# A change to a kernel

A Trainium2 kernel in raw Bass. Each change is traced through the code before it is run; then its result is given, and at the end why.

## The inputs

From the reference program:

~~~python
D_MODEL = 1024
BATCH = 1
SEQ = 256
DEPTH = 1
MIX_WIDTH = D_MODEL
POOL_WIDTH = MIX_WIDTH // 2
POOL_WINDOWS = (2, 4, 8, 16)
N_POOL_GROUPS = len(POOL_WINDOWS)
POOL_GROUP_WIDTH = POOL_WIDTH // N_POOL_GROUPS
ATTN_WIDTH = MIX_WIDTH - POOL_WIDTH
HEAD_DIM = 64
N_HEADS = ATTN_WIDTH // HEAD_DIM
IN_WIDTH = POOL_WIDTH + 3 * ATTN_WIDTH + N_HEADS
D_FF = 4 * D_MODEL
BLOCK_Q = 128
LN_EPS = 1e-5
NEG_INF = -1e30
ALPHA = float((2.0 * DEPTH) ** 0.25)
BETA = float((8.0 * DEPTH) ** -0.25)
DEPTH_2 = 2
N_MIXERS = 4
EPS = 1e-6
D_FF_2 = 2816
REL_BUCKETS = 32
REL_MAX_DIST = 2048
REL_HEADS = 8
A_HEADS = 8
A_HEAD_DIM = D_MODEL // A_HEADS
IDX_HEADS = 8
IDX_DIM = 64
TOPK_MAX = 256
Q_BLOCK = 128
A_SPLITS = (D_MODEL, 2 * D_MODEL, 3 * D_MODEL,
            3 * D_MODEL + IDX_HEADS * IDX_DIM,
            3 * D_MODEL + IDX_HEADS * IDX_DIM + IDX_DIM)
A_IN = 3 * D_MODEL + IDX_HEADS * IDX_DIM + IDX_DIM + IDX_HEADS
B_CHUNK = 128
B_HALF = 3 * D_MODEL
B_GROUPS = 8
def setup_inputs(seed=0):
    out = dict(first_inputs(seed))
    for name, value in second_inputs(seed + 1).items():
        if name != "x":
            out[name + "_2"] = value
    return out
def setup_inputs(seed=0):
    import zlib
    import numpy as np
    out = dict(_drawn_inputs(seed))
    spreads = {}
    factors = {'b_b_in_2': 3.995, 'b_ln_g_2': 3.398, 'b_ln_b_2': 8.0, 'b_b_sp_2': 3.303}
    for name, (base, spread) in spreads.items():
        noise = np.random.default_rng([zlib.crc32(name.encode()), seed]).standard_normal(out[name].shape)
        drawn = base * np.exp(spread * noise) if base else spread * noise
        out[name] = __import__('jax').numpy.asarray(drawn.astype(out[name].dtype))
    for name, factor in factors.items():
        out[name] = (out[name] * factor).astype(out[name].dtype)
    return out
~~~

## The kernel

This version passes the check below. Parts that the changes do not touch are left out, as marked.

~~~python
from collections import namedtuple
from contextlib import ExitStack
import numpy as np
import concourse.bass as bass
from concourse import mybir
F32 = mybir.dt.float32
F32R = mybir.dt.float32r
ACT = mybir.ActivationFunctionType
ALU = mybir.AluOpType
AX_X = mybir.AxisListType.X
P = 128
SEQ = 256
TT = SEQ // P
D = 1024
KD = D // P
N = 512
# ... lines 17 to 22 left out
HEADS = 8
# ... lines 24 to 32 left out
BUCKETS, MAX_DIST = 32, 2048
# ... lines 34 to 61 left out
def spread(ap, dims):
    return bass.AP(tensor=ap.tensor, offset=ap.offset, ap=[ap.ap[0]] + dims)
Fused = namedtuple("Fused", "chunks tiles rows s lead start up down gated")
Unit = namedtuple("Unit", "kind m i last to factor wait")
# ... lines 66 to 74 left out
def build(nc, dr):
    with ExitStack() as ctx:
# ... lines 77 to 90 left out
        xt = sb("xt", [P, 2, KD, SEQ], F32R)
# ... lines 92 to 96 left out
        bspb = sb("bspb", [P, 8, P])
        reg = sb("reg", [P, 7168])
        idr = sb("idr", [P, P], F32R)
        idf = sb("idf", [P, P])
        causal = sb("causal", [P, P])
        st = sb("st", [P, 264])
        acc = ctx.enter_context(nc.psum_tensor("acc", [P, 4, N], F32))
        mm = ctx.enter_context(nc.psum_tensor("mm", [P, 2, N], F32))
        tp = ctx.enter_context(nc.psum_tensor("tp", [P, 2, N], F32))
        SQ, RSTD, VAR, MV, BN, WI, PSC, BF, LRSTD = 0, 2, 4, 6, 10, 82, 106, 110, 166
        GAIN, BU = 192, 240
# ... lines 108 to 115 left out
        hi_done, lo_done, slab_used = sem("hi_done"), sem("lo_done"), sem("slab_used")
        const_loaded, half_set, idr_ready = sem("const_loaded"), sem("half_set"), sem("idr_ready")
# ... lines 118 to 127 left out
        FUSED = "unit_ready crossed evac scaled gate_ready hid_ready hi_ready ht_ready acc_ready"
        PROJ = "unit_ready evac"
# ... lines 130 to 142 left out
        at = [0]
        def slabs(n):
            at[0] += n
            return dict(first=at[0] - n, count=n)
        w_in = stage("w_in", PROJ, **slabs(9))
        gates = stage("gates", "z_ready abs_ready exp_ready ln_ready cf_ready nc_hi nc_ready cq_ready rows_ready rows_copied")
        pool = stage("pool", "d_ready d_copied y_ready hi_ready xt_ready")
        att1 = stage("att1", ATT)
        w_out = stage("w_out", "acc_ready", **slabs(4))
        l0 = stage("l0", LAYER)
        mlp = stage("mlp", "unit_ready crossed evac hid_ready hi_ready ht_ready acc_ready", **slabs(4 * (DFF1 // 512)))
# ... lines 154 to 158 left out
        a_out = stage("a_out", "acc_ready", **slabs(4))
# ... lines 160 to 165 left out
        SLABS = at[0]
# ... lines 167 to 173 left out
        def unit_list(stg, parts):
            out, m, ready = [], stg.first, 0
            for kind, dest, step, factor in parts:
                for i in range(1 if kind == "wide" else 2):
                    last = kind == "wide" or i == 1
                    ready += not last
                    out.append(Unit(
                        kind=kind, m=m, i=i, last=last, to=None if dest is None else dest + i * step,
                        factor=factor,
                        wait=(slab_used, m + (1 if kind == "wide" else 2)) if last
                        else (stg.unit_ready, ready)))
                m += 1 if kind == "wide" else 2
            assert m == stg.end
            return out
        IN_UNITS = unit_list(w_in, [("tokens", V1, N, None), ("wide", 0, 0, None), ("turned", QT1, N, DH1 ** -0.5),
                                    ("turned", KT1, N, None), ("tokens", U1, N, None)])
        A_UNITS = unit_list(a_in, [("tokens", V2, D, None), ("wide", 0, 0, None), ("turned", None, 0, None),
                                   ("turned", QT2, N, None), ("turned", QT2 + D, N, None),
                                   ("turned", KT2, N, None), ("turned", KT2 + D, N, None),
                                   ("tokens", V2 + N, D, None)])
# ... lines 194 to 199 stand in the diff
        GROUPS = [(t, hh) for t in range(TT) for hh in range(2)]
        ptf, att = hlf[:, 0, :], hlf[:, 1, :]
        nc_hi, nc_lo = ht[0:HEADS, 0, 1, 2, :], ht[0:HEADS, 0, 1, 3, :]
        def scores_of(g):
            pair = acc[:, 2 * (g % 2):2 * (g % 2) + 2, :].rearrange("p b (i n) -> p (b i) n", i=2)
            return pair[:, :, 0:P * (GROUPS[g][0] + 1)]
        forget = acc[:, :, :].rearrange("p b (i n) -> p (b i) n", i=2)
        forget_tile1 = vec[:, :, :].rearrange("p r (i n) -> p (r i) n", n=SEQ)
        def half_of(head):
            return 64 * (head % 4 // 2), (2 * (head // 4) + head % 2) * SEQ
# ... lines 210 to 217 left out
        def acc_done(eng, src, ready, last):
            if last:
                eng.wait_ge(slab_used, src.end)
            else:
                eng.wait_ge(src.acc_ready, ready)
        def unit_done(eng, stg, f, c, i):
            if i == 0:
                eng.wait_ge(stg.unit_ready, c + 1)
            else:
                eng.wait_ge(slab_used, f.up[c] + 2)
# ... lines 228 to 247 left out
        def slab_half(w, m, half):
            return w[:, m, half * D:(half + 1) * D]
# ... lines 250 to 273 left out
        def _(pq):
# ... lines 275 to 282 left out
            def power(n, value, eps, t, ready, base=0, to=LRSTD):
                pq.wait_ge(ready, base + t + 1)
                steps[0] += 1
                nc.gpsimd.tensor_scalar(st[:, VAR + t:VAR + t + 1], st[:, value:value + 1], eps, None,
                                        ALU.add).then_inc(pool_step, 1)
                pq.wait_ge(pool_step, steps[0])
                nc.gpsimd.tensor_tensor(st[:, to + t:to + t + 1], st[:, VAR + t:VAR + t + 1],
# ... lines 290 to 295 left out
            pq.dma_start(causal[:, :], dr["causal"]).then_inc(const_loaded, 16)
            for place, name in ((reg[0:BUCKETS, BUCK:BUCK + DISTS], "buckets"),
                                (reg[0:BUCKETS, REL:REL + HEADS], "rel_table"),
                                (reg[:, POOLW:POOLW + 4 * P], "pool_w"),
                                (st[:, PSC:PSC + 4], "pool_scale"),
                                (st[0:HEADS, BF:BF + 1], "b_f"),
# ... lines 302 to 305 left out
            pq.wait_ge(gates.z_ready, 1)
# ... lines 307 to 309 left out
            pq.dma_start(dr["table"], reg[0:HEADS, TABLE:TABLE + DISTS]).then_inc(table_stored, 16)
# ... lines 311 to 322 left out
            pq.dma_start(tables, bass.AP(tensor=table.tensor, offset=table.offset,
                                         ap=[[0, P], [1, HEADS * DISTS]])).then_inc(tables_stored, 16)
            b_sp = dr["b_sp"]
            pq.dma_start(bspb[:, :, :].rearrange("p g n -> p (g n)"),
# ... lines 327 to 336 left out
            pq.dma_start(htf[:, :].rearrange("p (i n) -> p i n", i=HEADS),
                         bass.AP(tensor=tables.tensor, offset=tables.offset + P - 1,
                                 ap=[[HEADS * DISTS - 1, P], [DISTS, HEADS], [1, SEQ]]))\
# ... lines 340 to 376 left out
        def _(act):
            def hi(m):
                act.wait_ge(raw_loaded[m % RAW], 16 * (m // RAW + (m % RAW == 2)))
                if m >= RING:
                    act.wait_ge(slab_used, m - RING + 1)
                nc.scalar.activation(whi[:, m % RING, :], raw[:, m % RAW, :], ACT.Copy).then_inc(hi_done, 1)
            splits = Splits(hi, SLABS)
            def tp_to_xt(ready, g, k, t, done):
                act.wait_ge(ready, g + 1)
                nc.scalar.activation(xt[:, 0, k:k + 4, t * P:(t + 1) * P], by_head(tp[:, g % 2, :]),
                                     ACT.Copy).then_inc(done, 1)
            def xt_hi(n, g):
                j, t = n.order[g]
                act.wait_ge(n.tp_ready, n.groups + g + 1)
                to, src = xt[:, 0, 4 * j:4 * j + 4, t * P:(t + 1) * P], by_head(acc[:, 2 * t + j, :])
                if n.gain is None:
                    ins = nc.scalar.activation(to, src, ACT.Copy)
                else:
                    for k in range(4):
                        at = n.gain + 4 * j + k
# ... lines 397 to 418 left out
            def rb_copy(n):
                act.wait_ge(n.row_ready, n.rows + 1)
                nc.scalar.activation(rb[:, :], acc[:, 0, 0:SEQ], ACT.Copy).then_inc(n.rb_ready, 1)
            def fused(stg, f, n, gate):
                def crossed(c, i):
# ... lines 424 to 427 left out
                    nc.scalar.activation(halves_of(unit_buf(c, i)), pair[:, :, SEQ:N], ACT.Copy)\
                      .then_inc(stg.crossed, 1)
                def hidden_hi(c, i):
                    act.wait_ge(stg.hid_ready, 2 * c + i + 1)
                    if f.gated:
                        to, src = ht[:, c % 2, 0, i, :], unit_buf(c, i)[:, 0:SEQ]
                    else:
                        to = ht[:, c % 2, 0, 2 * i:2 * i + 2, :].rearrange("p q n -> p (q n)")
                        src = unit_buf(c, i)
                    nc.scalar.activation(to, src, ACT.Copy).then_inc(stg.hi_ready, 1)
# ... lines 438 to 468 left out
            def gelu_gate(c, i):
                for b in range(2):
                    act.wait_ge(mixb.scaled, 4 * c + 2 * i + b + 1)
                    x, at = unit_buf(c, i)[:, b * SEQ:(b + 1) * SEQ], BU + 4 * c + 2 * i + b
                    ins = nc.scalar.activation(x, x, ACT.Gelu_apprx_tanh, bias=st[:, at:at + 1])
                ins.then_inc(mixb.gate_ready, 1)
            def attention(a, tiles, base, end, between=None):
# ... lines 476 to 488 left out
                def turned(g):
                    if g >= 2:
                        act.wait_ge(a.pv_ready, g)
                    for kb in range(GROUPS[g][0] + 1):
                        n = key_blocks(g) + kb
                        act.wait_ge(a.tp_ready, n + 1)
                        nc.scalar.activation(ptf[:, place_of(g) + kb * N:place_of(g) + (kb + 1) * N],
                                             tp[:, n % 2, :], ACT.Copy).then_inc(a.pt_ready, 1)
# ... lines 497 to 530 left out
            for i, ks in enumerate(PIECES):
                act.wait_ge(piece_loaded[i], 32)
                nc.scalar.activation(x_part(0, ks), x_piece(ks), ACT.Copy).then_inc(x_hi, 1)
                nc.scalar.activation(w_piece(whi, ks), w_piece(raw, ks), ACT.Copy)\
                  .then_inc(hi_done if ks[-1] % 4 == 3 else piece_hi, 1)
            act.wait_ge(raw_loaded[2], 16)
            for b in range(2):
                nc.scalar.activation(slab_half(whi, 2, b), slab_half(raw, 2, b), ACT.Copy)\
# ... lines 539 to 542 left out
            nc.scalar.activation(idr[:, :], idf[:, :], ACT.Copy).then_inc(idr_ready, 1)
            for n, u in enumerate(IN_UNITS):
                if n == GATE_UNIT + 2:
                    z, e = reg[0:HEADS, GZ:GZ + SEQ], reg[0:HEADS, GE:GE + SEQ]
                    act.wait_ge(gates.z_ready, 1)
                    nc.scalar.activation(e, z, ACT.Abs).then_inc(gates.abs_ready, 1)
                    act.wait_ge(gates.abs_ready, 1)
                    nc.scalar.activation(e, e, ACT.Exp, scale=-1.0).then_inc(gates.exp_ready, 1)
                    act.wait_ge(gates.exp_ready, 1)
                    nc.scalar.activation(e, e, ACT.Ln, bias=1.0).then_inc(gates.ln_ready, 1)
                if n == GATE_UNIT + 3:
# ... lines 554 to 562 stand in the diff
                    act.wait_ge(pool.y_ready, g // 2 + 1)
                    nc.scalar.activation(xt[:, 0, g, :], mm[:, g // 2, g % 2 * SEQ:(g % 2 + 1) * SEQ], ACT.Copy,
                                         scale=st[:, PSC + g:PSC + g + 1]).then_inc(pool.hi_ready, 1)
            attention(att1, WIDTH // P, WIDTH // P, w_in.end, pooled)
            norm(n0, squares=False)
            fused(mlp, f_mlp, None, lambda c, i: None)
            norm(n1)
            fused(ffa, f_ffa, n1, silu_gate(ffa))
            norm(n2)
            def relus(g):
# ... lines 573 to 590 left out
            for n, u in enumerate(B_UNITS):
# ... lines 592 to 594 left out
                v = reg[:, u.to:u.to + N]
# ... lines 596 to 602 left out
            for j, to, done in ((0, VAR + 1, first_sum), (1, SQ + 1, n7.sq_ready)):
                act.wait_ge(n7.sum_ready, n7.groups + j + 3)
                nc.scalar.activation(reg[:, JUNK + j * N:JUNK + (j + 1) * N], h[:, 1, j * N:(j + 1) * N], ACT.Square,
                                     scale=D ** -0.5, accum_out=st[:, to:to + 1]).then_inc(done, 1)
# ... lines 607 to 609 left out
            nc.scalar.activation(x, x, ACT.Copy, scale=st[:, RSTD + 1:RSTD + 2]).then_inc(xn_ready_act, 1)
        @block.vector
        def _(dve):
            steps = [0]
            def step(ins):
# ... lines 615 to 622 left out
            def half(t, j):
# ... lines 624 to 632 left out
            def layer_sum(src, t, j):
                acc_done(dve, src, (2 if src is w_out else 1) + t, (t, j) == (1, 1))
                step(nc.vector.scalar_tensor_tensor(half(t, j), half(t, j), ALPHA, acc[:, 2 * t + j, :],
                                                    ALU.mult, ALU.add))
                step(nc.vector.bn_stats(st[:, BN + 6 * j:BN + 6 * j + 6], half(t, j)))
# ... lines 638 to 640 left out
            def layer_rest(l, n, t, v):
# ... lines 642 to 644 left out
                for j in range(2):
                    step(nc.vector.scalar_tensor_tensor(half(t, j), half(t, j), st[:, MV + 2 * t:MV + 2 * t + 1],
                                                        vec_of(v, N, j * N), ALU.subtract, ALU.mult))
                dve.wait_ge(l.rstd_ready, t + 1)
                for j in range(2):
                    ins = nc.vector.scalar_tensor_tensor(
                        half(t, j), half(t, j), st[:, LRSTD + t:LRSTD + t + 1], vec_of(v + 1, N, j * N),
                        ALU.mult, ALU.add)
                    ins.then_inc(n.sum_ready, 1)
            def rms(n, t, v):
# ... lines 655 to 657 left out
                for j in range(2):
                    nc.vector.scalar_tensor_tensor(xn_tile(t)[:, j * N:(j + 1) * N], half(t, j),
                                                   st[:, RSTD + t:RSTD + t + 1], vec_of(v, N, j * N),
                                                   ALU.mult, ALU.mult).then_inc(xn_ready, 1)
            def add_acc(n, src, g, factor, ready, last):
                j, t = n.order[g]
                acc_done(dve, src, ready, last)
                nc.vector.scalar_tensor_tensor(half(t, j), acc[:, 2 * t + j, :],
                                               st[:, RSTD + t:RSTD + t + 1] if factor is None else factor, half(t, j),
                                               ALU.mult, ALU.add).then_inc(n.sum_ready, 1)
            def xt_lo(n, g):
                j, t = n.order[g]
                dve.wait_ge(n.hi_ready, n.groups + g + 1)
                place = slice(4 * j, 4 * j + 4), slice(t * P, (t + 1) * P)
                to, hi = xt[:, 1, place[0], place[1]], xt[:, 0, place[0], place[1]]
                src = by_head(acc[:, 2 * t + j, :])
                if n.gain is None:
                    ins = nc.vector.tensor_tensor(to, src, hi, ALU.subtract)
                else:
                    for k in range(4):
                        at = n.gain + 4 * j + k
                        ins = nc.vector.scalar_tensor_tensor(to[:, k, :], src[:, k, :], st[:, at:at + 1],
# ... lines 680 to 703 left out
            def fused(stg, f, n, unit):
                def taken(c, i):
                    dve.wait_ge(stg.crossed, 2 * c + i + 1)
                    pair = pair_of(stg, i)
                    nc.vector.tensor_tensor(halves_of(unit_buf(c, i)), pair[:, :, 0:SEQ],
                                            halves_of(unit_buf(c, i)), ALU.add).then_inc(stg.evac, 1)
# ... lines 710 to 714 left out
                def hidden_lo(c, i):
                    dve.wait_ge(stg.hi_ready, 2 * c + i + 1)
                    if f.gated:
                        x = unit_buf(c, i)[:, 0:SEQ]
                        hi, to = ht[:, c % 2, 0, i, :], ht[:, c % 2, 1, i, :]
                    else:
                        x = unit_buf(c, i)
                        hi, to = (ht[:, c % 2, part, 2 * i:2 * i + 2, :].rearrange("p q n -> p (q n)")
                                  for part in range(2))
                    nc.vector.tensor_tensor(to, x, hi, ALU.subtract).then_inc(stg.ht_ready, 1)
# ... lines 725 to 787 left out
            def normalize_v(c, t):
# ... lines 789 to 799 left out
                step(nc.vector.scalar_tensor_tensor(x, x, st[:, MV + 2 * t:MV + 2 * t + 1], gain,
                                                    ALU.subtract, ALU.mult))
                nc.vector.scalar_tensor_tensor(x, x, st[:, LRSTD + t:LRSTD + t + 1], shift, ALU.mult, ALU.add)\
                  .then_inc(vln.done, 1)
            def attention(a, width, tiles, base, end, post, between, filler):
                def maxima(g):
                    t, hh = GROUPS[g]
# ... lines 807 to 812 left out
                    step(nc.vector.tensor_reduce(mx, s, AX_X, ALU.max))
                    if a is att1:
                        cq = st[:, CQ + 8 * t + 4 * hh:CQ + 8 * t + 4 * hh + 4]
                        step(nc.vector.tensor_tensor(mx, mx, cq, ALU.add))
# ... lines 817 to 819 left out
                def scaled(g):
                    dve.wait_ge(a.pv_ready, g + 1)
                    r = RS + 4 * g
                    step(nc.vector.reciprocal(st[:, REC:REC + 4], st[:, r:r + 4]))
                    if g == 2:
                        dve.wait_ge(a.xtp_ready, tiles // 4)
                    hh = GROUPS[g][1]
                    nc.vector.tensor_tensor(by_head(att[:, hh * 4 * width:(hh + 1) * 4 * width]),
                                            by_head(mm[:, g % 2, 0:4 * width]),
                                            spread(st[:, REC:REC + 4], [[1, 4], [0, width]]), ALU.mult)\
# ... lines 830 to 834 left out
                if a is att1:
                    maxima(0)
                    maxima(1)
                    evacuate(w_in, len(IN_UNITS) - 2, IN_UNITS[-2])
# ... lines 839 to 868 left out
            def evacuate(stg, n, u):
                dve.wait_ge(*u.wait)
                if u.kind == "wide" and stg is w_in:
                    nc.vector.tensor_scalar(reg[0:HEADS, GZ:GZ + SEQ], mm[0:HEADS, n % 2, 0:SEQ],
                                            st[0:HEADS, BF:BF + 1], None, ALU.add).then_inc(gates.z_ready, 1)
                    return
                if u.kind == "wide":
                    dve.wait_ge(n2.rb_ready, n2.rows + 1)
                    nc.vector.tensor_copy(reg[64:64 + HEADS, SEL:SEL + SEQ], mm[64:64 + HEADS, n % 2, 0:SEQ])\
                      .then_inc(idx.wi_copied, 1)
                    for half in range(2):
                        ins = nc.vector.tensor_tensor(reg[64 * half:64 * half + 64, KI:KI + SEQ],
# ... lines 881 to 884 left out
                to = hid[:, u.i * N:(u.i + 1) * N] if queries else reg[:, u.to:u.to + N]
                if stg is a_in and u.kind == "tokens":
                    if n < 2:
                        dve.wait_ge(n2.rstd_ready, n2.tiles + u.i + 1)
                    ins = nc.vector.tensor_scalar(to, mm[:, n % 2, :], st[:, RSTD + u.i:RSTD + u.i + 1], None,
                                                  ALU.mult)
                elif stg is a_in:
                    ins = nc.vector.tensor_tensor(halves_of(to), halves_of(mm[:, n % 2, :]),
                                                  spread(rb[:, :], [[0, 2], [1, SEQ]]), ALU.mult)
                elif u.factor is None:
                    ins = nc.vector.tensor_copy(to, mm[:, n % 2, :])
                else:
                    ins = nc.vector.tensor_scalar(to, mm[:, n % 2, :], u.factor, None, ALU.mult)
                ins.then_inc(stg.evac, 1)
                if stg is a_in and n == GATE_UNIT + 1:
                    dve.wait_ge(idx.wi_turned, 1)
                    for t in range(TT):
                        step(nc.vector.tensor_scalar(st[:, WI + 8 * t:WI + 8 * t + 8], tp[:, 0, 8 * t:8 * t + 8],
                                                     st[:, RSTD + t:RSTD + t + 1], HEADS ** -0.5,
# ... lines 904 to 923 left out
            step(nc.vector.memset(reg[0:HEADS, ONES:ONES + SEQ], 1.0))
            for n, u in enumerate(IN_UNITS[:-2]):
                splits.upto(u.m + (3 if n < 2 else 4))
                if n == GATE_UNIT:
                    dve.wait_ge(small_loaded, 7 * 16)
                evacuate(w_in, n, u)
                if n > 0 and n != GATE_UNIT + 2:
                    splits.upto(u.m + RING - 1)
                if n == GATE_UNIT + 2:
                    z, e = reg[0:HEADS, GZ:GZ + SEQ], reg[0:HEADS, GE:GE + SEQ]
                    cf = reg[0:HEADS, CF:CF + SEQ]
                    dve.wait_ge(gates.ln_ready, 1)
                    step(nc.vector.scalar_tensor_tensor(z, z, 0.0, e, ALU.min, ALU.subtract))
                    step(nc.vector.tensor_tensor_scan(cf, reg[0:HEADS, ONES:ONES + SEQ], z, 0.0,
                                                      ALU.mult, ALU.add))
                    nc.vector.tensor_scalar(reg[0:HEADS, NCF:NCF + SEQ], cf, -1.0, None, ALU.mult)\
                      .then_inc(gates.cf_ready, 1)
                    dve.wait_ge(gates.nc_hi, 1)
                    nc.vector.tensor_tensor(nc_lo, reg[0:HEADS, NCF:NCF + SEQ], nc_hi, ALU.subtract)\
                      .then_inc(gates.nc_ready, 1)
# ... lines 944 to 960 stand in the diff
                step(nc.vector.tensor_tensor(s, s, rows[:, 4 * hh:4 * hh + 4, :], ALU.add))
            def pooled():
                evacuate(w_in, len(IN_UNITS) - 1, IN_UNITS[-1])
                for p in range(2):
                    dve.wait_ge(pool.d_ready, p + 1)
                    nc.vector.tensor_copy(htf[:, p * N:(p + 1) * N], mm[:, p, :]).then_inc(pool.d_copied, 1)
                for g in range(4):
                    dve.wait_ge(pool.hi_ready, 2 * (g // 2) + 2)
                    nc.vector.scalar_tensor_tensor(xt[:, 1, g, :], mm[:, g // 2, g % 2 * SEQ:(g % 2 + 1) * SEQ],
# ... lines 970 to 976 left out
            attention(att1, DH1, WIDTH // P, WIDTH // P, w_in.end, forget_and_mask, pooled, first_sums)
# ... lines 978 to 987 left out
            def index(g):
                t, hh = GROUPS[g]
# ... lines 990 to 992 left out
                for i in range(4):
                    rel = hlf[:, g % 2, i * keys:(i + 1) * keys]
                    w = WI + 8 * t + 4 * hh + i
                    if hh == 0 and i == 0:
                        step(nc.vector.tensor_scalar(score, rel, st[:, w:w + 1], 0.0, ALU.mult, ALU.add))
                    elif i < 3:
                        step(nc.vector.scalar_tensor_tensor(score, rel, st[:, w:w + 1], score,
                                                            ALU.mult, ALU.add))
                    else:
                        nc.vector.scalar_tensor_tensor(score, rel, st[:, w:w + 1], score, ALU.mult, ALU.add)\
                          .then_inc(idx.rel_used, 1)
                        dve.wait_ge(idx.rel_used, g + 1)
            def select(t, part):
                keys = P * (t + 1)
                score, sel = reg[:, SCORE:SCORE + keys], reg[:, SEL + t * SEQ:SEL + t * SEQ + keys]
                if part == 0:
                    diagonal = reg[:, SCORE + keys - P:SCORE + keys]
                    step(nc.vector.tensor_tensor(diagonal, diagonal, causal[:, :], ALU.add))
                for r in range(TOPK // 16):
                    step(nc.vector.max(out=st[:, TOP:TOP + 8], in_=score))
                    step(nc.vector.match_replace(out=score, in_to_replace=st[:, TOP:TOP + 8],
# ... lines 1014 to 1016 left out
                step(nc.vector.tensor_scalar(sel, score, TAKEN / 2, MASKED, ALU.is_gt, ALU.mult))
                diagonal = reg[:, SEL + t * SEQ + keys - P:SEL + t * SEQ + keys]
                step(nc.vector.tensor_tensor(diagonal, diagonal, causal[:, :], ALU.add))
            for n, u in enumerate(A_UNITS[:-2]):
# ... lines 1021 to 1023 left out
                if n > 0:
                    splits.upto(u.m + (RING - (n in (GATE_UNIT, QI_UNIT - 1)) if n < LAST_A - 3 else 2))
# ... lines 1026 to 1030 left out
            def bias_and_select(g, s):
                t, hh = GROUPS[g]
                keys = P * (t + 1)
                bias = htf[:, :].rearrange("p (i n) -> p i n", i=HEADS)[:, 4 * hh:4 * hh + 4, SEQ - keys:SEQ]
                step(nc.vector.scalar_tensor_tensor(s, s, DH2 ** -0.5, bias, ALU.mult, ALU.add))
                sel = reg[:, SEL + t * SEQ:SEL + t * SEQ + keys]
                step(nc.vector.tensor_tensor(s, s, spread(sel, [[0, 4], [1, keys]]), ALU.add))
# ... lines 1038 to 1045 left out
            def stats(n):
                u = B_UNITS[n]
                dve.wait_ge(b_in.gelu_ready, n + 1)
                at = BN + 36 * u.i + 6 * (n // 2)
                return nc.vector.bn_stats(st[:, at:at + 6], reg[:, u.to:u.to + N])
            for n, u in enumerate(B_UNITS):
# ... lines 1052 to 1055 left out
                nc.vector.scalar_tensor_tensor(reg[:, u.to:u.to + N], mm[:, n % 2, :],
                                               st[:, RSTD + u.i:RSTD + u.i + 1],
                                               vec_of(4 + n // 4, N, (n // 2 % 2) * N), ALU.mult, ALU.add)\
# ... lines 1059 to 1062 left out
            step(stats(len(B_UNITS) - 1))
# ... lines 1064 to 1075 left out
            for j in range(2):
                add_acc(n7, ffd, 2 + j, None, 2, j == 1)
                dve.wait_ge(n7.sum_ready, n7.groups + 3 + j)
                if j == 0:
                    step(nc.vector.tensor_tensor(xn_tile(1)[:, 0:N], half(1, 0), vec_of(11, N, 0), ALU.mult))
                else:
                    nc.vector.tensor_tensor(xn_tile(1)[:, N:D], half(1, 1), vec_of(11, N, N), ALU.mult)\
# ... lines 1083 to 1087 left out
        def _(pe):
# ... lines 1089 to 1098 left out
            def row(m, k, half):
                return [w[:, m % RING, k * D + half * N:k * D + (half + 1) * N] for w in (whi, wlo)]
            def wide(m, k, start, n):
                return [w[:, m % RING, k * SEQ + start:k * SEQ + start + n] for w in (whi, wlo)]
            def token_part(bank, m, t, ks, ready=None, release=False):
                for k in ks:
                    if k % 4 == 0:
                        pe.wait_ge(lo_done, m + k // 4 + 1)
                    ins = product(mm[:, bank, :], x_tile(k, t), col(m + k // 4, k % 4), k == 0, k == KD - 1)
                    if release and k % 4 == 3:
                        ins.then_inc(slab_used, 1)
                if ready is not None:
# ... lines 1111 to 1117 stand in the diff
                    elif n - 2 == GATE_UNIT:
                        pe.wait_ge(gates.z_ready, 1)
                    else:
                        pe.wait_ge(stg.evac, n - 2)
                if u.kind == "tokens":
                    token_unit(n % 2, u.m, u.i, u.last, stg.unit_ready)
                elif u.kind == "turned":
                    for j in range(2):
                        if j == 1 and middle is not None:
                            middle()
                        for k in range(KD):
                            if k % 4 == 0:
                                pe.wait_ge(lo_done, u.m + k // 4 + 1)
                            ins = product(mm[:, n % 2, j * SEQ:(j + 1) * SEQ],
                                          col(u.m + k // 4, k % 4, (2 * u.i + j) * P, P), x_all(k),
# ... lines 1133 to 1138 stand in the diff
                    for k in range(KD):
                        if stg is w_in and k == 0:
                            pe.wait_ge(piece_lo, parts + 1)
                        elif k == (4 if stg is w_in else 0):
                            pe.wait_ge(lo_done, u.m + 1)
                        ins = product(mm[:, n % 2, 0:SEQ], wide(u.m, k, 0, P), x_all(k), k == 0, k == KD - 1)
                    ins.then_inc(slab_used, 1)
            def out_part(stg, t, j, half):
                n = stg.end - stg.first
                m = stg.first + j
                pe.wait_ge(lo_done, m + 1)
                for k in range(2):
                    ins = product(acc[:, 2 * t + half, :], x_tile(2 * j + k, t), row(m, k, half),
                                  j == 0 and k == 0, j == n - 1 and k == 1)
                return ins
            def out_slab(stg, t, j):
# ... lines 1155 to 1158 left out
                for k in range(2):
                    for half in range(2):
                        ins = product(acc[:, 2 * t + half, :], x_tile(2 * j + k, t), row(m, k, half),
                                      j == 0 and k == 0, j == n - 1 and k == 1)
                        if t == 0 and j == n - 1 and k == 1:
                            ins.then_inc(stg.acc_ready, 1)
                if t == 1:
                    ins.then_inc(slab_used, 1)
            def turn_group(n, g):
                j, t = n.order[g]
                pe.wait_ge(n.sum_ready, n.groups + g + 1)
                for k in range(4):
                    ins = nc.tensor.transpose(acc[:, 2 * t + j, k * P:(k + 1) * P],
                                              h[:, t, (4 * j + k) * P:(4 * j + k + 1) * P], idf[:, :])
                ins.then_inc(n.tp_ready, 1)
            def x_ready(n, j, t):
                pe.wait_ge(n.xt_ready, n.groups + n.order.index((j, t)) + 1)
            def turn_rstd(n):
                pe.wait_ge(n.rstd_ready, n.tiles + TT)
                for t in range(TT):
                    ins = nc.tensor.transpose(acc[:, 0, t * P:(t + 1) * P],
                                              spread(st[:, RSTD + t:RSTD + t + 1], [[0, P]]), idf[:, :])
                ins.then_inc(n.row_ready, 1)
            def token_pair(n, stg, units):
# ... lines 1183 to 1185 left out
                turn_group(n, 3)
# ... lines 1187 to 1189 left out
                token_part(0, u.m, 0, range(4, KD), stg.unit_ready)
                x_ready(n, 1, 1)
                token_part(1, u.m, 1, range(4, KD), release=True)
            def fused(stg, f, norm, following=None):
# ... lines 1194 to 1198 left out
                def across(out, m, at, ks):
                    def both_parts():
                        for k in ks:
                            w = col(m + k // 4, k % 4, at, P)
                            ins = nc.tensor.matmul(halves_of(out), w[0], xt[:, :, k, :], start=k == 0,
                                                   stop=k == KD - 1)
                        return ins
                    def high_part():
                        for k in ks:
                            w = col(m + k // 4, k % 4, at, P)
# ... lines 1209 to 1216 left out
                def across_tile(out, m, at, t, ks=range(KD)):
                    tile = slice(t * P, (t + 1) * P)
                    both = halves_of(out)[:, :, tile]
                    for k in ks:
                        if k % 4 == 0:
                            pe.wait_ge(lo_done, m + k // 4 + 1)
                        w = col(m + k // 4, k % 4, at, P)
                        if k < KD - 1:
# ... lines 1225 to 1230 left out
                def up(c, i):
# ... lines 1232 to 1236 left out
                    for b in range(2):
                        for part in range(2):
                            ins = across(bank(i, b), f.up[c], at_of(i, b), range(4 * part, 4 * part + 4))
                            if i == 1 and b == 1:
                                ins.then_inc(slab_used, 1)
                    if i == 0:
                        ins.then_inc(stg.unit_ready, 1)
                def up_by_half():
# ... lines 1245 to 1247 left out
                    turn_group(norm, 3)
                    across(bank(0, 1), f.up[0], at_of(0, 1), range(4))
                    across(bank(1, 0), f.up[0], at_of(1, 0), range(4))
                    across(bank(1, 1), f.up[0], at_of(1, 1), range(4)).then_inc(slab_used, 1)
                    x_ready(norm, 1, 0)
                    x_ready(norm, 1, 1)
                    across(bank(0, 0), f.up[0], at_of(0, 0), range(4, KD))
                    across(bank(0, 1), f.up[0], at_of(0, 1), range(4, KD)).then_inc(stg.unit_ready, 1)
                    across(bank(1, 0), f.up[0], at_of(1, 0), range(4, KD))
                    across(bank(1, 1), f.up[0], at_of(1, 1), range(4, KD)).then_inc(slab_used, 1)
                def up_by_tile():
# ... lines 1259 to 1262 left out
                    turn_group(norm, 2)
                    across_tile(bank(1, 1), f.up[0], at_of(1, 1), 0)
                    turn_group(norm, 3)
# ... lines 1266 to 1272 left out
                    ins.then_inc(slab_used, 2)
                def down(c, q, t, half):
# ... lines 1275 to 1277 left out
                    return product(acc[:, 2 * t + half, :], [ht[:, c % 2, part, q, t * P:(t + 1) * P] for part in range(2)],
                                   row(m, q % 2, half), c == 0 and q == 0, c == last and q == f.tiles - 1)
                def downs(c, i):
                    for q in [i] if f.gated else [2 * i, 2 * i + 1]:
# ... lines 1282 to 1284 left out
                        if i == 1:
                            ins.then_inc(slab_used, 1)
                        if stg is mixb and q == 2 * i + (c == 0):
                            spatial(c + 1, i)
                def tail_by_half():
                    rest = [(c, q) for c in ((last - 1, last) if f.gated else (last,)) for q in range(f.tiles)]
                    for c, q in rest:
                        for t in range(TT):
                            ins = down(c, q, t, 0)
                            if (c, q) == rest[-1]:
                                ins.then_inc(stg.acc_ready, 1)
# ... lines 1296 to 1299 left out
                    ins.then_inc(stg.acc_ready, 1)
                    turn_group(following, 1)
                    for n, (c, q) in enumerate(rest):
# ... lines 1303 to 1305 left out
                        if q % 2 == 1:
                            ins.then_inc(slab_used, 1)
                def tail_by_tile():
# ... lines 1309 to 1312 left out
                    ins.then_inc(stg.acc_ready, 1)
                    for c, q in rest:
                        ins = down(c, q, 1, 0)
                    ins.then_inc(stg.acc_ready, 1)
                    for n, (c, q) in enumerate(rest):
# ... lines 1318 to 1320 left out
                        if q % 2 == 1:
                            ins.then_inc(slab_used, 1)
                def tail_at_end():
                    rest = [(c, q) for c in (last - 1, last) for q in range(f.tiles)]
                    for c, q in rest:
                        for half in range(2):
                            ins = down(c, q, 0, half)
                    ins.then_inc(stg.acc_ready, 1)
                    for c, q in rest:
                        ins = down(c, q, 1, 0)
                    ins.then_inc(stg.acc_ready, 1)
                    for c, q in rest:
                        ins = down(c, q, 1, 1)
                        if q % 2 == 1:
                            ins.then_inc(slab_used, 1)
# ... lines 1336 to 1347 left out
                by_half = following is not None and following.order is BY_HALF
# ... lines 1349 to 1359 left out
                elif following is None:
# ... lines 1361 to 1363 left out
            def attention(a, score, value, width, out, between, filler, following, v_ready):
                tiles = HEADS * width // P
                def scores(g):
                    t, hh = GROUPS[g]
                    if g >= 2:
                        pe.wait_ge(a.p_ready, g - 1)
                    for i in range(4):
                        ins = score(scores_of(g)[:, i, :], t, 4 * hh + i, P * (t + 1))
                    ins.then_inc(a.sc_ready, 1)
                def turn_probs(g):
                    t, hh = GROUPS[g]
# ... lines 1375 to 1386 left out
                def values(g):
                    t, hh = GROUPS[g]
# ... lines 1389 to 1392 left out
                    for i in range(4):
                        for kb in range(t + 1):
                            p = place_of(g) + kb * N + i * P
                            ins = nc.tensor.matmul(mm[:, g % 2, i * width:(i + 1) * width], ptf[:, p:p + P],
                                                   value(kb, 4 * hh + i), start=kb == 0, stop=kb == t)
# ... lines 1398 to 1411 left out
                if a is att1:
# ... lines 1413 to 1438 left out
                    out_part(out, 1, 2, 0)
                    out_part(out, 1, 3, 0).then_inc(out.acc_ready, 1)
                    turn_group(following, 0)
                    out_part(out, 1, 2, 1).then_inc(slab_used, 1)
                    turn_group(following, 1)
                    out_part(out, 1, 3, 1).then_inc(slab_used, 1)
# ... lines 1445 to 1454 left out
                filler(lambda: turn_att(0))
                turn_probs(2)
                pe.wait_ge(a.xt_ready, tiles // 4)
                out_slab(out, 0, 0)
                values(2)
                turn_probs(3)
                out_slab(out, 0, 1)
                values(3)
                out_slab(out, 0, 2)
# ... lines 1464 to 1481 stand in the diff
                pe.wait_ge(x_lo, i + 1)
                if ks[-1] % 4 == 3:
                    pe.wait_ge(lo_done, ks[-1] // 4 + 1)
                else:
                    parts += 1
                    pe.wait_ge(piece_lo, parts)
                for t in range(TT):
                    for k in ks:
                        ins = product(mm[:, t, :], x_tile(k, t), col(k // 4, k % 4), k == 0, k == KD - 1)
                    if t == 0 and ks[-1] == KD - 1:
# ... lines 1492 to 1508 stand in the diff
                    pe.wait_ge(w_in.evac, n - 2)
                token_part(n % 2, IN_UNITS[n].m, t, range(4 * part, 4 * part + 4),
                           w_in.unit_ready if (t, part) == (0, 1) else None, t == 1)
            pool_unit(0, 0)
            pe.wait_ge(small_loaded, 7 * 16)
            nc.tensor.matmul(tp[0:HEADS, 1, 0:DISTS], reg[0:BUCKETS, REL:REL + HEADS],
                             reg[0:BUCKETS, BUCK:BUCK + DISTS], start=True, stop=True).then_inc(table_ready, 1)
            pe.wait_ge(gates.cf_ready, 1)
            pe.wait_ge(const_loaded, 32)
            for t in range(TT):
                ins = nc.tensor.transpose(tp[:, 0, 8 * t:8 * t + 8], reg[0:HEADS, CF + t * P:CF + (t + 1) * P],
# ... lines 1520 to 1526 stand in the diff
                                        reg[r:r + 64, KT1 + c:KT1 + c + keys], start=True, stop=True)
            def pooled():
                pe.wait_ge(bands_loaded, 16)
                pe.wait_ge(w_in.evac, len(IN_UNITS) - 1)
                band = h[:, :, :].rearrange("p t d -> p (t d)")
                def banded(out, t, kind, g, first, last):
                    b = (4 * kind + g) * P
                    return nc.tensor.matmul(out, reg[:, U1 + t * N + g * P:U1 + t * N + (g + 1) * P],
                                            band[:, b:b + P], start=first, stop=last)
# ... lines 1536 to 1550 left out
            attention(att1, score1, lambda kb, head: reg[:, V1 + kb * N + head * DH1:
                                                         V1 + kb * N + (head + 1) * DH1],
                      DH1, w_out, pooled, None, n0, lambda g: None)
            pe.wait_ge(idr_ready, 1)
            fused(mlp, f_mlp, n0, n1)
            fused(ffa, f_ffa, n1, n2)
            def index_scores(g):
                t, hh = GROUPS[g]
# ... lines 1559 to 1563 left out
                for i in range(4):
                    head = 4 * hh + i
                    r, c = half_of(head)
# ... lines 1567 to 1572 left out
            for n, u in enumerate(A_UNITS[:-2]):
                if n >= 2:
                    project(a_in, n, u, (lambda: index_scores(0)) if n == QI_UNIT + 1 else None)
                if n == GATE_UNIT + 1:
                    pe.wait_ge(idx.wi_copied, 1)
                    for t in range(TT):
                        ins = nc.tensor.transpose(tp[:, 0, 8 * t:8 * t + 8],
                                                  reg[64:64 + HEADS, SEL + t * P:SEL + (t + 1) * P],
                                                  idf[64:64 + HEADS, 64:64 + HEADS])
# ... lines 1582 to 1586 left out
            def score2(out, t, head, keys):
                c = head * SEQ
                return nc.tensor.matmul(out, reg[:, QT2 + c + t * P:QT2 + c + (t + 1) * P],
                                        reg[:, KT2 + c:KT2 + c + keys], start=True, stop=True)
            def v_tile0():
                project(a_in, LAST_A - 1, A_UNITS[LAST_A - 1])
            def v_tile1(turn):
# ... lines 1594 to 1598 left out
                token_part(LAST_A % 2, u.m, u.i, range(4, KD), release=True)
            def v_ready(g):
                pe.wait_ge(a_in.evac, LAST_A + (g >= 2))
            attention(att2, score2, lambda kb, head: reg[:, V2 + kb * D + head * DH2:
                                                         V2 + kb * D + (head + 1) * DH2],
# ... lines 1604 to 1608 left out
            for n, u in enumerate(B_UNITS):
                if n >= 2:
                    project(b_in, n, u)
# ... lines 1612 to 1627 left out
def bands():
    s, to = np.arange(P)[:, None], np.arange(P)[None, :]
    out = np.zeros((P, 3, len(WINDOWS), P), np.float32)
    for g, w in enumerate(WINDOWS):
        back = to - s
        near = (back >= 0) & (back < w)
        out[:, 0, g] = near / np.minimum(to + 1, w) - (back == 0)
# ... lines 1635 to 1637 left out
def bucket_rows():
    d = np.maximum(SEQ - 1 - np.arange(DISTS), 0)
    half = BUCKETS // 2
    far = np.log(np.maximum(d, 1).astype(np.float32) / np.float32(half)) / np.float32(np.log(MAX_DIST / half))
    bucket = np.where(d < half, d, np.minimum(half + (far * np.float32(half)).astype(np.int32), BUCKETS - 1))
    return (np.arange(BUCKETS)[:, None] == bucket[None, :]).astype(np.float32)
def kernel(**inputs):
# ... lines 1645 to 1647 left out
    x, w_in, w_mix = a["x"][0], a["w_in"][0], a["a_w_in_2"][0]
    q = WIDTH
    fout = 4 * WIDTH
    gate = np.zeros((D, P), w_in.dtype)
    gate[:, :HEADS] = w_in[:, fout:fout + HEADS]
    qi, ki = 3 * D, 3 * D + HEADS * DI
    key = w_mix[:, ki:ki + DI]
    index = np.concatenate([key, w_mix[:, ki + DI:ki + DI + HEADS]], 1)
# ... lines 1656 to 1662 left out
    def paired(w, start):
        heads = start + np.arange(HEADS * 64).reshape(2, 2, 2, 64)
        return column_slabs(w, heads.transpose(0, 2, 1, 3).reshape(-1))
    slabs = np.concatenate(
        [cols(w_in, 3 * q), wide_slab(gate), paired(w_in, q), paired(w_in, 2 * q), cols(w_in, 0),
# ... lines 1668 to 1684 left out
    s, to = np.arange(P)[None, :], np.arange(P)[:, None]
# ... lines 1686 to 1712 left out
~~~

## The check

Each version is built for the chip and then run in the instruction-level simulator with its race detector on. The run must end, and the outputs must be finite and agree with the reference within bounds. A version can fail by a data race, a semaphore race, a deadlock, NaN or inf, wrong values, a read of memory that it has not written, or a refusal by the build. The simulator fills memory that was never written with NaN and refuses most reads of bytes that still belong to an earlier tile.

## Change 1, to the kernel above

~~~diff
--- before.py
+++ after.py
@@ -194,6 +194,7 @@
         B_UNITS = unit_list(b_in, [("tokens", VB + c * N, HALF_B, None) for c in range(HALF_B // N)])
         LAST_A = len(A_UNITS) - 1
         GATE_UNIT = 2
+        FIRST_PICK = 4
         QI_UNIT = 4
         INDEX_AFTER = {4: 0, 5: 1, 8: 2, 9: 3}
         SELECT_AFTER = {6: (0, 0), 7: (0, 1), 9: (1, 0), 10: (1, 1)}
@@ -554,9 +555,10 @@
                     act.wait_ge(gates.cf_ready, 1)
                     nc.scalar.activation(nc_hi, reg[0:HEADS, NCF:NCF + SEQ], ACT.Copy).then_inc(gates.nc_hi, 1)
                 if n == GATE_UNIT + 4:
-                    act.wait_ge(gates.rows_ready, 1)
-                    nc.scalar.activation(forget_tile1[:, :, 0:P], forget[:, :, 0:P], ACT.Copy)\
-                      .then_inc(gates.rows_copied, 1)
+                    for hh in range(2):
+                        act.wait_ge(gates.rows_ready, hh + 1)
+                        nc.scalar.activation(forget_tile1[:, 4 * hh:4 * hh + 4, 0:P], forget[:, 4 * hh:4 * hh + 4, 0:P],
+                                             ACT.Copy).then_inc(gates.rows_copied, 1)
                 splits.upto(u.m + RING)
             def pooled():
                 for g in range(4):
@@ -944,17 +946,20 @@
                     splits.upto(u.m + RING - 1)
                 if n == GATE_UNIT + 3:
                     dve.wait_ge(const_loaded, 32)
-                    dve.wait_ge(gates.rows_copied, 1)
-                    for to, at in ((bspb[:, :, :], 0), (forget_tile1[:, :, P:SEQ], P)):
-                        nc.vector.tensor_tensor(to, forget[:, :, at:at + P], spread(causal[:, :], [[0, HEADS], [1, P]]),
-                                                ALU.add).then_inc(gates.rows_copied, 1)
+                    for hh in range(2):
+                        dve.wait_ge(gates.rows_copied, 3 * hh + 1)
+                        heads = slice(4 * hh, 4 * hh + 4)
+                        for to, at in ((bspb[:, heads, :], 0), (forget_tile1[:, heads, P:SEQ], P)):
+                            nc.vector.tensor_tensor(to, forget[:, heads, at:at + P],
+                                                    spread(causal[:, :], [[0, 4], [1, P]]), ALU.add)\
+                              .then_inc(gates.rows_copied, 1)
                 if n == len(IN_UNITS) - 3:
                     dve.wait_ge(table_ready, 1)
                     nc.vector.tensor_copy(reg[0:HEADS, TABLE:TABLE + DISTS], tp[0:HEADS, 1, 0:DISTS])\
                       .then_inc(table_copied, 1)
                     dve.wait_ge(gates.cq_ready, 1)
                     step(nc.vector.tensor_copy(st[:, CQ:CQ + 16], tp[:, 0, 0:16]))
-            dve.wait_ge(gates.rows_copied, 3)
+            dve.wait_ge(gates.rows_copied, 6)
             def forget_and_mask(g, s):
                 t, hh = GROUPS[g]
                 rows = (bspb, forget_tile1)[t]
@@ -1111,7 +1116,7 @@
                     ins.then_inc(ready, 1)
             def token_unit(bank, m, t, last, ready):
                 token_part(bank, m, t, range(KD), None if last else ready, last)
-            def project(stg, n, u, middle=None):
+            def project(stg, n, u, middle=None, within=None):
                 if n >= 2:
                     if stg is not w_in or n - 2 < GATE_UNIT:
                         pe.wait_ge(stg.evac, n - 1)
@@ -1133,6 +1138,8 @@
                                           k == 0, k == KD - 1)
                             if u.last and j == 1 and k % 4 == 3:
                                 ins.then_inc(slab_used, 1)
+                            if within is not None:
+                                within(KD * j + k)
                     if not u.last:
                         ins.then_inc(stg.unit_ready, 1)
                 else:
@@ -1464,18 +1471,17 @@
                 turn_att(1)
                 out_slab(out, 0, 3)
                 pe.wait_ge(a.xt_ready, tiles // 4 + 1)
-                for half in range(2):
-                    for j in range(2):
-                        ins = out_part(out, 1, j, half)
-                        if half == 1:
-                            ins.then_inc(slab_used, 1)
+                out_part(out, 1, 0, 0)
+                out_part(out, 1, 1, 0)
                 pe.wait_ge(a.xt_ready, tiles // 2)
+                out_part(out, 1, 2, 0)
                 turn_group(following, 0)
+                out_part(out, 1, 3, 0).then_inc(out.acc_ready, 1)
                 turn_group(following, 1)
-                out_part(out, 1, 2, 0)
-                out_part(out, 1, 3, 0).then_inc(out.acc_ready, 1)
+                out_part(out, 1, 0, 1).then_inc(slab_used, 1)
+                turn_group(following, 2)
+                out_part(out, 1, 1, 1).then_inc(slab_used, 1)
                 out_part(out, 1, 2, 1).then_inc(slab_used, 1)
-                turn_group(following, 2)
                 out_part(out, 1, 3, 1).then_inc(slab_used, 1)
             parts = 0
             for i, ks in enumerate(PIECES):
@@ -1492,17 +1498,21 @@
                         ins.then_inc(w_in.unit_ready, 1)
                 if ks[-1] % 4 == 3:
                     ins.then_inc(slab_used, 1)
+            def forget_row(step):
+                head = step - FIRST_PICK
+                if not 0 <= head < HEADS:
+                    return
+                if head == 0:
+                    pe.wait_ge(gates.nc_ready, 1)
+                    pe.wait_ge(idr_ready, 1)
+                pick = spread(idr[0:HEADS, head:head + 1], [[0, P]])
+                nc.tensor.matmul(forget[:, head, :], pick, nc_hi, start=True, stop=False)
+                ins = nc.tensor.matmul(forget[:, head, :], pick, nc_lo, start=False, stop=True)
+                if head % 4 == 3:
+                    ins.then_inc(gates.rows_ready, 1)
             for n, u in enumerate(IN_UNITS[:-2]):
                 if n >= 2:
-                    project(w_in, n, u)
-                if n == GATE_UNIT + 3:
-                    pe.wait_ge(gates.nc_ready, 1)
-                    pe.wait_ge(idr_ready, 1)
-                    for head in range(HEADS):
-                        pick = spread(idr[0:HEADS, head:head + 1], [[0, P]])
-                        nc.tensor.matmul(forget[:, head, :], pick, nc_hi, start=True, stop=False)
-                        ins = nc.tensor.matmul(forget[:, head, :], pick, nc_lo, start=False, stop=True)
-                    ins.then_inc(gates.rows_ready, 1)
+                    project(w_in, n, u, within=forget_row if n == GATE_UNIT + 4 else None)
             def pool_unit(t, part):
                 n = len(IN_UNITS) - 2 + t
                 if part == 0:
@@ -1520,7 +1530,7 @@
                                           idf[0:HEADS, 0:HEADS])
             ins.then_inc(gates.cq_ready, 1)
             pe.wait_ge(w_in.evac, len(IN_UNITS) - 3)
-            pe.wait_ge(gates.rows_copied, 3)
+            pe.wait_ge(gates.rows_copied, 6)
             def score1(out, t, head, keys):
                 r, c = half_of(head)
                 return nc.tensor.matmul(out, reg[r:r + 64, QT1 + c + t * P:QT1 + c + (t + 1) * P],
~~~

### Trace

1. The diff, in order.
- `FIRST_PICK = 4` is a new constant.
- ACT copies `forget` into `forget_tile1` in two halves; it touches `acc`, `vec`, `rows_ready` and `rows_copied`.
- DVE adds `causal` in two halves; it touches `bspb`, `vec` and `rows_copied`, whose final count goes from 3 to 6.
- `project` gains `within`, called with `KD * j + k`.
- The second attention's tail is reordered; it touches `acc`, `xt`, `acc_ready`, `slab_used` and the `turn_group` calls.
- `forget_row` replaces the block after unit 5 and runs inside unit 6.
- PE's wait before the scores goes from 3 to 6.

2. Indices for the picks. `IN_UNITS` has nine entries: tokens 0 and 1 (m=0), wide 2 (m=2), turned 3 and 4 (m=3), turned 5 and 6 (m=5), tokens 7 and 8 (m=7). `GATE_UNIT + 4` is 6, a turned unit, so `within` is reached. Its argument runs 0 to 15. Step 4 gives head 0, step 7 head 3 and the first `rows_ready`, step 11 head 7 and the second. Steps 0 to 3 and 12 to 15 return. All eight heads are written. The slab increment is attached to the product's `ins` before `within` is called, and `forget_row` has its own local `ins`.

3. Does a pick spoil an open accumulation? Unit 6 accumulates into `mm` bank 0. Head h writes `acc` bank h // 2. The Trainium skill's PSUM page says `first_mm` clears bits over its own 2 KiB bank only, so the `mm` sum survives. Heads 0 and 1 share an `acc` bank, but head 0's `stop=True` matmul precedes head 1's `start=True`. The operands are those of the removed block, and the waits on `nc_ready` and `idr_ready` moved with it to head 0.

4. Can the new place deadlock? Unit 6 waits for `evac` 4, which units 0, 1, 3 and 4 supply, and for `lo_done` 6 and 7. DVE runs `splits.upto(u.m + 4)`, up to 9, before evacuating unit 5, so these do not depend on its later wait for `rows_copied`. ACT reaches n=6 after `splits.upto(5 + RING)`; its last slab needs `slab_used` 5, which unit 4 completes. `nc_ready` comes from DVE's n=4 trip. Afterwards `pool_unit(0, 0)` asks for `evac` 5, already given. No cycle among the printed lines.

5. Bank conflicts in the halves. Heads 0 to 3 lie in banks 0 and 1, heads 4 to 7 in banks 2 and 3. ACT copies banks 0 and 1 after `rows_ready` 1 while PE writes 2 and 3. DVE reads banks 0 and 1 after `rows_copied` 1, when ACT may be in 2 and 3. For hh=1 DVE waits for 4. No pair shares a bank. ACT writes columns 0:P of `forget_tile1` and DVE writes P:SEQ, so those are disjoint too.

6. Is `rows_copied` ambiguous, since ACT's second increment may come between DVE's? Before DVE's hh=1 half at most 2 (ACT) + 2 (DVE) = 4 increments exist, so 4 means all of them. For the value 1, the first is ACT's hh=0 copy, because ScalarE is strict FIFO and DVE adds nothing earlier. The total is 2 + 4 = 6, matching both final waits. The new slices have shapes [P,4,128], with `spread(causal, [[0,4],[1,P]])` to match; each DVE add has one PSUM input. This hunk closes.

7. The attention tail. This is the path after `filler(lambda: turn_att(0))`, outside the printed `if a is att1` tail. With width DH2 the slices cover D, so `tiles` is 8. `xt_ready` 3 covers k=0..3 of tile 1, and 4 covers k=4..7. `out_part(out, 1, j, half)` uses `x_tile(2 * j + k, t)` for k=0,1: j=0 reads k=0,1, j=1 reads 2,3, j=2 reads 4,5, j=3 reads 6,7. The parts (1,2,0) and (1,3,0) follow the wait for 4. Their sum in `acc` bank 2 has j=0 first and j=3 last, and so does bank 3. Neither accumulation order is broken.

8. `acc_ready`: `out_slab(out, 0, 3)` gives two increments, one per half, and `out_part(out, 1, 3, 0)` the third. `slab_used` still rises by four, but the first now follows `turn_group(following, 1)`, which needs `sum_ready` for group 1. Could DVE need that slab before its sum? The DVE lines of the attention's end are left out, so this is not settled.

9. Which group is `following` 2? In the earlier code groups 0 and 1 were turned before bank 2 was finished, so both must be tile 0, in banks 0 and 1. Group 2 was turned before `out_part(out, 1, 3, 1)` finished bank 3. `turn_group` writes `acc[:, 2 * t + j, :]`, so group 2 must be bank 2: j=0, t=1.

10. What does group 2 set free? `turn_group` ends with `ins.then_inc(n.tp_ready, 1)`. ACT's `xt_hi(n, 2)` does `act.wait_ge(n.tp_ready, n.groups + g + 1)` and then writes `xt[:, 0, 4 * j:4 * j + 4, t * P:(t + 1) * P]`, which is k=0..3 of tile 1. DVE's `xt_lo` follows on `hi_ready` and writes `xt[:, 1, ...]` at the same place.

11. Who still reads those bytes? In the earlier order only `out_part(out, 1, 3, 1)` came after `turn_group(following, 2)`: it reads k=6,7, outside k=0..3. Now `out_part(out, 1, 1, 1)` also comes after it, and reads `x_tile(2, 1)` and `x_tile(3, 1)`. The definition of `x_tile` is left out; `tp_to_xt` fills `xt` for this projection, and `xt_ready` guards these reads. So PE reads k=2,3 of tile 1 while ACT may overwrite them.

12. Is there another order? PE's increments after that matmul go to `slab_used`, and `xt_hi` waits only on `tp_ready`, signalled before it. The Trainium skill says MATMULs complete in program order, so `tp_ready` covers the parts before the transpose, but not the later `out_part(out, 1, 1, 1)`. Its `lo_done` wait orders PE behind DVE, not ACT behind PE. A wait in the left-out caller of `xt_hi` could close it; the printed function has none, and the old order needed none. The part (1,2,1) reads k=4,5 and is safe. Groups 0 and 1 write tile 0, while all remaining reads are of tile 1, so those turns are safe.

13. Weighing. The forget rows hold up: banks, counts and shapes all close. The later slab release leaves a small, unsettled chance of deadlock. The clear fault is `turn_group(following, 2)` moved ahead of `out_part(out, 1, 1, 1)`: ACT's write of `xt` k=0..3, tile 1, is unordered with PE's read of k=2,3. The forecast is a data race on `xt`.

Verdict before the run: it fails with a data race (chance of passing: 9 in 100).

### Result

The version failed with a data race.

~~~text
RaceCondition: Single-core race (core 0)
WRITE(xt) without proper synchronization with prior op READ(xt) which is PE instruction #3349, but this WRITE is only synchronized with PE instructions through #3347.
Prior Instruction I-8861 :  PE Matmult out=[dt.float32@acc_set+1536:[[2048, 128], [1, 512]]] in=[dt.float32r@wlo_set+8704:[[12288, 128], [1, 512]], dt.float32r@xt_set+640:[[4096, 128], [1, 128]]] start_tensor_calc=False stop_tensor_calc=False tile_size=(128, 128) tile_position=(0, 0) 
Current Instruction I-1400 : ACT Activation out=[dt.float32r@xt_set+640:[[4096, 128], [1, 128]]] in=[dt.float32@acc_set+1280:[[2048, 128], [1, 128]], 0, dt.float32@st_set+210:[[264, 128], [1, 1]], 0] func=ActivationFunctionType.Copy 
~~~

## Trying a fix

Steps 10 to 12 found it. PE #3349 reads `xt` from 640, which is k=2, tile 1, into `acc` bank 3 (1536). ACT's I-1400 writes the same place from `acc` 1280, ordered only through #3347. Group 2's turn must follow `out_part(out, 1, 1, 1)`.

~~~diff
--- before.py
+++ after.py
@@ -1480,6 +1480,6 @@
                 turn_group(following, 1)
                 out_part(out, 1, 0, 1).then_inc(slab_used, 1)
+                out_part(out, 1, 1, 1).then_inc(slab_used, 1)
                 turn_group(following, 2)
-                out_part(out, 1, 1, 1).then_inc(slab_used, 1)
                 out_part(out, 1, 2, 1).then_inc(slab_used, 1)
                 out_part(out, 1, 3, 1).then_inc(slab_used, 1)
~~~

The turn's `tp_ready` now follows every read of k=0..3 in tile 1; the later parts read k=4..7. No count changes. The failing run reached ACT's write for group 2 with only the j=0 slab of this tail released before the turn, so releasing j=1 earlier should not create a deadlock. A second race hidden later in the run is the remaining risk, and it looks small. Chance of passing: 93 in 100.

The patched version passed the check.

The pass confirms that turning group 2 behind `out_part(out, 1, 1, 1)` cures the race; it was not run on a chip. The later release of the j=0 slab did not deadlock here. The patch puts one output part back ahead of that turn and keeps the rest of the change. "Group 2's turn must follow" is too strong: an ACT wait on a PE increment after that part would also do. The halved forget rows were not tested alone.

## Why change 1 failed

The deciding rule comes from the code and the message: a semaphore increment attached to a matmul or transpose covers the PE work before it, not matmuls issued later. In the kernel before the change, all parts for j=0 and j=1 stood before every `turn_group(following, ...)` of this tail, and that order, with ACT's wait on `tp_ready`, protected the operands that group 2's copy overwrites.

The Trainium skill's architecture page says engines run independently and calls unsynchronised access a real hazard, so a chip could compute with overwritten operands (not run).

The trace in hindsight. The forecast was right, and by the true cause.

Step 4 overstates one wait: `evac` 5 "already given". It is unit 5's evacuation, and no printed PE wait before `pool_unit(0, 0)` covers it; that wait itself does. DVE issues the evacuation ahead of its `rows_copied` waits, so no cycle follows.

Step 9 inferred the group order, and the addresses confirm it for group 2. Step 12 left open a wait in the left-out caller of `xt_hi`; the message shows that none closed the race. Step 8's doubt about the late slab release is answered for the simulator: the patched version still releases the first slab after `turn_group(following, 1)` and passes, with the halved forget rows in place.

To carry over. When a transpose that signals another engine is moved earlier among matmuls, list the operand bytes that engine overwrites after the signal, and check that no matmul now issued behind the transpose still reads them, unless that engine also waits for an increment that covers the matmul.
